# A change to a kernel

A Trainium2 kernel in Tile for eight cores. Each change is traced through the code before it is run; then its result is given, and at the end why.

## The inputs

From the reference program:

~~~python
D_MODEL = 2048
BATCH = 1
SEQ = 512
DEPTH = 1
CHUNK = 64
Q_BLOCK = 128
SB_HEADS = 8
SB_HEAD_DIM = 128
SB_WIDTH = SB_HEADS * SB_HEAD_DIM
SGU_GROUPS = 8
SGU_GROUP_DIM = 128
SGU_WIDTH = SGU_GROUPS * SGU_GROUP_DIM
SGU_LEN = 128
D_FF = 4 * D_MODEL
IN_COLS = 3 * SB_WIDTH + 2 * SGU_WIDTH + 2 * D_MODEL
EPS = 1e-6
kernel_name = "hybrid_stickbreak_sgu_block"
_drawn_inputs = setup_float32
def setup_float32(seed: int = 0) -> dict:
    key = jax.random.key(0)
    ks = jax.random.split(key, 16)
    f32 = jnp.float32
    nrm = lambda k, shape, s: jax.random.normal(k, shape, f32) * s
    return {
        "x": nrm(ks[0], (BATCH, SEQ, D_MODEL), 1.0),
        "g_mix": 1.0 + nrm(ks[1], (DEPTH, D_MODEL), 0.05),
        "w_in": nrm(ks[2], (DEPTH, D_MODEL, IN_COLS), D_MODEL ** -0.5),
        "g_q": 1.0 + nrm(ks[3], (DEPTH, SB_HEADS, SB_HEAD_DIM), 0.05),
        "g_k": 1.0 + nrm(ks[4], (DEPTH, SB_HEADS, SB_HEAD_DIM), 0.05),
        "sgu_ln_g": 1.0 + nrm(ks[5], (DEPTH, SGU_WIDTH), 0.05),
        "sgu_ln_b": nrm(ks[6], (DEPTH, SGU_WIDTH), 0.02),
        "w_spatial": nrm(ks[7], (DEPTH, SGU_GROUPS, SGU_LEN, SGU_LEN), SGU_LEN ** -0.5),
        "b_spatial": 1.0 + nrm(ks[8], (DEPTH, SGU_GROUPS, SGU_LEN), 0.05),
        "w_oa": nrm(ks[9], (DEPTH, SB_WIDTH, D_MODEL), SB_WIDTH ** -0.5),
        "w_ob": nrm(ks[10], (DEPTH, SGU_WIDTH, D_MODEL), SGU_WIDTH ** -0.5),
        "w_out": nrm(ks[11], (DEPTH, D_MODEL, D_MODEL), D_MODEL ** -0.5),
        "g_ff": 1.0 + nrm(ks[12], (DEPTH, D_MODEL), 0.05),
        "w_ff1": nrm(ks[13], (DEPTH, D_MODEL, D_FF), D_MODEL ** -0.5),
        "w_ff2": nrm(ks[14], (DEPTH, D_FF, D_MODEL), D_FF ** -0.5),
    }
def setup_float32(seed=0):
    import zlib
    import numpy as np
    out = dict(_drawn_inputs(seed))
    spreads = {}
    factors = {'g_q': 7.947, 'g_k': 7.617, 'sgu_ln_g': 3.799, 'sgu_ln_b': 8.0, 'b_spatial': 3.626}
    for name, (base, spread) in spreads.items():
        noise = np.random.default_rng([zlib.crc32(name.encode()), seed]).standard_normal(out[name].shape)
        drawn = base * np.exp(spread * noise) if base else spread * noise
        out[name] = __import__('jax').numpy.asarray(drawn.astype(out[name].dtype))
    for name, factor in factors.items():
        out[name] = (out[name] * factor).astype(out[name].dtype)
    return out
def setup_inputs():
    return {k: jnp.asarray(v).astype(jnp.bfloat16) for k, v in setup_float32(0).items()}
~~~

## The kernel

This version passes the check below.

~~~python
import concourse.bass as bass
from concourse import mybir
BF = mybir.dt.bfloat16
F32 = mybir.dt.float32
ALU = mybir.AluOpType
ACT = mybir.ActivationFunctionType
CORES = ("core_a", "core_b", "hbm")
GROUPS = [list(range(8))]
EPS = 1e-6
NEG = -30000.0
def input_shard_spec():
    return {
        "x": (None, None, CORES),
        "g_mix": (None, CORES),
        "g_q": (None, CORES, None),
        "g_k": (None, CORES, None),
        "sgu_ln_g": (None, CORES),
        "sgu_ln_b": (None, CORES),
        "w_spatial": (None, CORES, None, None),
        "b_spatial": (None, CORES, None),
        "w_oa": (None, None, CORES),
        "w_ob": (None, None, CORES),
        "w_out": (None, None, CORES),
        "g_ff": (None, CORES),
        "w_ff1": (None, None, CORES),
        "w_ff2": (None, None, CORES),
    }
def kernel(tc, ins, outs):
    nc = tc.nc
    PE, V, S, G, SP = nc.tensor, nc.vector, nc.scalar, nc.gpsimd, nc.sync
    out = outs[0]
    x = ins["x"]
    ET = mybir.EngineType
    DEP = mybir.DependencyInfo(mybir.DependencyClass.Sync, mybir.DependencyReason.DATA)
    with (
        tc.sbuf_pool(name="const", bufs=1) as cp,
        tc.sbuf_pool(name="acts", bufs=1) as ap_,
        tc.sbuf_pool(name="tmp", bufs=4) as tp,
        tc.psum_pool(name="mm", bufs=4) as mmp,
        tc.psum_pool(name="zz", bufs=2) as zzp,
        tc.psum_pool(name="sm", bufs=2) as smp,
        tc.manual_schedule(engines={ET.PE, ET.Activation, ET.DVE, ET.SP}),
    ):
        last = {}
        T = {}
        waiting = []
        def defer(n, fn):
            waiting.append([n, fn])
        def MM(*a, **k):
            last["pe"] = PE.matmul(*a, **k)
            for w in waiting:
                w[0] -= 1
            while waiting and waiting[0][0] <= 0:
                waiting.pop(0)[1]()
        def TR(*a):
            last["pe"] = PE.transpose(*a)
        def mm(dt=F32, shape=None):
            return mmp.tile(shape or [128, 512], dt, name="mm", tag="mm")
        def sm(shape, dt=F32):
            return smp.tile(shape, dt, name="sm", tag="sm")
        def A(i, shape, name):
            return ap_.tile(shape, BF, name=name, tag=f"A{i}")
        xo = ap_.tile([128, 4, 256], BF, name="xo")
        xr = x[0].rearrange("(t p) c -> p t c", p=128)
        S.dma_start(out=xo[:, 0:1], in_=xr[:, 0:1])
        S.dma_start(out=xo[:, 1:4], in_=xr[:, 1:4])
        pid = SP.partition_id()
        w_in = ins["w_in"]
        sp_loads = []
        def load_win(tile, c0, col, n):
            for kh in range(2):
                d = SP.dma_start(
                    out=tile[:, kh * 8:(kh + 1) * 8, c0:c0 + n],
                    in_=w_in[0, kh * 1024:(kh + 1) * 1024, bass.ds(pid * n + col, n)].rearrange("(k p) c -> p k c", p=128),
                )
                sp_loads.append(d)
        pc = cp.tile([128, 2], BF, name="pc")
        S.dma_start(out=pc[:], in_=ins["g_mix"][0, :].rearrange("(k p) -> p k", p=128))
        S.preload_act_table_set("gelu_and_others")
        stag2 = cp.tile([128, 128], BF, name="stag2")
        zer = cp.tile([128, 512], BF, name="zer")
        onesf = cp.tile([128, 128], F32, name="onesf")
        V.memset(onesf[:], 1.0)
        V.memset(zer[:], 0.0)
        identf = cp.tile([128, 128], F32, name="identf")
        G.affine_select(out=identf[:], in_=onesf[:], compare_op=ALU.is_equal, fill=0.0, base=0, pattern=[[-1, 128]], channel_multiplier=1)
        ident = cp.tile([128, 128], BF, name="ident")
        id_op = V.tensor_copy(ident[:], identf[:])
        mhalf = cp.tile([128, 4], F32, name="mhalf")
        V.memset(mhalf[:], -0.5)
        V.memset(stag2[:], 0.0)
        w_ga = A(4, [128, 16, 256], "w_ga")
        w_vv = A(5, [128, 16, 256], "w_vv")
        w_qk = A(6, [128, 16, 256], "w_qk")
        w_gb = A(7, [128, 16, 256], "w_gb")
        w_u = ap_.tile([128, 16, 128], BF, name="w_u", tag="G0")
        def load_ga(k0, k1):
            return SP.dma_start(
                out=w_ga[:, k0:k1, :],
                in_=w_in[0, k0 * 128:k1 * 128, bass.ds(pid * 256 + 5120, 256)].rearrange("(k p) c -> p k c", p=128),
            )
        load_ga(0, 8)
        load_ga(8, 12)
        def load_rest():
            first = len(sp_loads)
            load_win(w_qk, 0, 0, 128)
            load_win(w_qk, 128, 1024, 128)
            load_win(w_vv, 0, 2048, 128)
            load_win(w_vv, 128, 4096, 128)
            load_win(w_u, 0, 3072, 128)
            load_win(w_gb, 0, 7168, 256)
            tc.add_manual_dep(sp_loads[first].ins, last["pe"].ins.name, DEP, reason="the x exchange goes first")
        wsp = cp.tile([128, 128], BF, name="wsp")
        rows = cp.tile([128, 128], BF, name="rows")
        def load_small():
            for d_, s_ in (
                (stag2[0:1, :], ins["g_q"][0, :, :]),
                (stag2[1:2, :], ins["g_k"][0, :, :]),
                (stag2[2:3, :], ins["sgu_ln_g"][:, :]),
                (stag2[3:5, :], ins["g_ff"][0, :].rearrange("(k p) -> k p", p=128)),
                (wsp[:], ins["w_spatial"][0, 0, :, :]),
                (stag2[5:6, :], ins["sgu_ln_b"][:, :]),
                (rows[:], ins["b_spatial"][0, 0, :].partition_broadcast(128)),
            ):
                d = S.dma_start(out=d_, in_=s_)
                tc.add_manual_dep(d.ins, evs[3].ins.name, DEP, reason="the x exchange goes first")
        w_ab = ap_.tile([128, 2, 8, 256], BF, name="w_ab", tag="w_ab")
        w_ob, w_oa = w_ab[:, 0], w_ab[:, 1]
        w1 = [ap_.tile([128, 16, 256], BF, name=f"w1_{i}") for i in range(4)]
        w2 = [ap_.tile([128, 8, 2, 256], BF, name="w2_0")]
        queue = []
        def later(dst, src):
            queue.append((dst, src))
        def halves(tile, src, n):
            r = src.rearrange("(k p) c -> p k c", p=128)
            for kh in range(2):
                later(tile[:, kh * n:(kh + 1) * n, :], r[:, kh * n:(kh + 1) * n, :])
        halves(w_ob, ins["w_ob"][0], 4)
        halves(w_oa, ins["w_oa"][0], 4)
        def later_wo():
            T["w_o"] = ap_.tile([128, 16, 256], BF, name="w_o", tag="w_o")
            r_ = ins["w_out"][0].rearrange("(k p) c -> p k c", p=128)
            for kh in (1, 0):
                queue.insert(4, (T["w_o"][:, kh * 8:(kh + 1) * 8, :], r_[:, kh * 8:(kh + 1) * 8, :]))
        for i in range(4):
            halves(w1[i], ins["w_ff1"][0, :, i * 256:(i + 1) * 256], 8)
        def later_w2(i):
            for j in range(2):
                later(w2[i][:, :, j, :], ins["w_ff2"][0].rearrange("(r f j p) c -> p f j r c", r=8, f=4, j=2, p=128)[:, i, j])
        def pace(n=1):
            for _ in range(n):
                if queue:
                    dst, src = queue.pop(0)
                    d = SP.dma_start(out=dst, in_=src)
                    tc.add_manual_dep(d.ins, last["pe"].ins.name, DEP, reason="pace the weight loads")
        pc2 = cp.tile([128, 8], F32, name="pc2")
        gq = cp.tile([128, 1], F32, name="gq")
        trif = cp.tile([128, 128], F32, name="trif")
        tri = cp.tile([128, 128], BF, name="tri")
        mask = cp.tile([128, 384], BF, name="mask")
        nones = cp.tile([128, 128], BF, name="nones")
        epsc = cp.tile([128, 1], F32, name="epsc")
        nident = cp.tile([128, 128], BF, name="nident")
        onesm = cp.tile([128, 128], BF, name="onesm")
        gk, lng, gff, nlnb = pc2[:, 1:2], pc2[:, 2:3], pc2[:, 3:5], pc2[:, 6:7]
        G.affine_select(out=trif[:], in_=onesf[:], compare_op=ALU.is_ge, fill=0.0, base=0, pattern=[[-1, 128]], channel_multiplier=1)
        def warmup(warm, n):
            for _ in range(n):
                PE.matmul(warm[:], zer[:, 0:128], zer[:], start=True, stop=True)
        def more_consts():
            V.tensor_scalar(tri[:], trif[:], -1.0, None, ALU.mult)
            V.memset(mask[:, 128:256], 1.0)
            for c0 in (0, 256):
                V.tensor_scalar(mask[:, c0:c0 + 128], trif[:], -1.0, 1.0, ALU.mult, ALU.add)
            V.memset(epsc[:], EPS)
            V.memset(onesm[:], 1.0 / 128.0)
        cur = {}
        def open_group(outs_, n):
            cur["cm"] = tc.collective(replica_groups=GROUPS, shared_outs=outs_, sems=n)
            cur["cc"] = cur["cm"].__enter__()
            cur["i"] = 0
        def close_group():
            cur["cm"].__exit__(None, None, None)
        def allgather(dst, src, how="R p f -> S p R f"):
            cc, i = cur["cc"], cur["i"]
            cur["i"] += 1
            cc.remote_dma_broadcast_einops(dst, src, remote_sem=cc.sems[i], repeat=how)
            cc.wait_inc(cc.sems[i], 16, acquire=[dst])
        xT = [A(2, [128, 2, 8, 256], "xT0"), A(3, [128, 2, 8, 264], "xT1")]
        x_snd = ap_.tile([128, 1032], BF, name="x_snd", tag="xsnd")
        ssq = cp.tile([128, 4], F32, name="ssq")
        ssq_all = xT[1][:, 1, :, 256:264]
        r = cp.tile([128, 4], F32, name="r")
        rT = cp.tile([128, 512], F32, name="rT")
        def xk(h, k):
            return xT[h][:, :, k // 2, (k % 2) * 128:(k % 2) * 128 + 128]
        def xkt(tb, k):
            return xT[tb // 2][:, tb % 2, k // 2, (k % 2) * 128:(k % 2) * 128 + 128]
        def prep(tb):
            pt = mm(BF, [128, 2, 128])
            for m in range(2):
                TR(pt[:, m, :], xo[:, tb, m * 128:(m + 1) * 128], ident[:])
            d = V.tensor_tensor(x_snd[:, tb * 256:tb * 256 + 256].rearrange("p (m t) -> p m t", m=2), pt[:], pc[:].unsqueeze(2).to_broadcast([128, 2, 128]), ALU.mult)
            jk = tp.tile([128, 256], BF, name="jk0", tag="jk", bufs=2)
            S.activation(jk[:], xo[:, tb, :], ACT.Square, accum_out=ssq[:, tb:tb + 1])
            n = 256
            if tb == 3:
                n = 264
                V.tensor_copy(x_snd[:, 1024:1028], ssq[:])
                V.tensor_tensor(x_snd[:, 1028:1032], ssq[:], x_snd[:, 1024:1028], ALU.subtract)
            if tb < 2:
                for e in range(2):
                    allgather(xT[0][:, tb].rearrange("p r (m t) -> p r m t", m=2)[:, :, :, e * 64:e * 64 + 64],
                              x_snd[:, tb * 256:tb * 256 + 256].rearrange("p (m t) -> p m t", m=2)[:, :, e * 64:e * 64 + 64], "R p m t -> S p R m t")
            else:
                allgather(xT[1][:, tb - 2, :, 0:n], x_snd[:, tb * 256:tb * 256 + n])
            return d
        def stat():
            V.tensor_reduce(r[:], ssq_all.rearrange("p r (e t) -> p t r e", e=2), mybir.AxisListType.XY, ALU.add)
            V.tensor_scalar(r[:], r[:], 1.0 / 2048.0, EPS, ALU.mult, ALU.add)
            G.tensor_tensor(r[:], r[:], mhalf[:], ALU.pow)
        rd = [cp.tile([128, 2, 128], BF, name=f"rd{h}") for h in range(2)]
        def rdiag(h):
            for b in range(2):
                rc = r[:, 2 * h + b:2 * h + b + 1]
                V.tensor_scalar(rd[h][:, b], nident[:], rc, None, ALU.mult)
        def rbc(h):
            ps = sm([128, 256])
            MM(ps[:], nones[:], rd[h][:].rearrange("p a b -> p (a b)"), start=True, stop=True)
            V.tensor_copy(rT[:, hs(h)], ps[:])
        def hs(h):
            return slice(h * 256, h * 256 + 256)
        def rTb(h):
            return rT[:, hs(h)].unsqueeze(1).to_broadcast([128, 2, 256])
        def proj(ps, w, h, m):
            for k in range(16):
                MM(ps, w[:, k, m * 128:(m + 1) * 128], xk(h, k), start=(k == 0), stop=(k == 15))
        tga = ap_.tile([128, 2, 2, 256], F32, name="tga")
        tgb = ap_.tile([128, 2, 2, 256], F32, name="tgb")
        def gate_evac(ps, tg, h):
            V.tensor_tensor(tg[:, h], ps[:], rTb(h), ALU.mult)
        def gate_tanh(tg, h):
            S.activation(tg[:, h], tg[:, h], ACT.Tanh, scale=0.5)
        v_sb = ap_.tile([128, 4, 128], BF, name="v_sb")
        vg = ap_.tile([128, 4, 128], F32, name="vg")
        st = cp.tile([128, 4, 2], F32, name="st")
        def vv(tb):
            ps = mm(F32, [128, 256])
            for k in range(16):
                MM(ps[:], xkt(tb, k), w_vv[:, k, :], start=(k == 0), stop=(k == 15))
            S.mul(vg[:, tb, :], ps[:, 128:256], r[:, tb:tb + 1])
            V.tensor_scalar(v_sb[:, tb, :], ps[:, 0:128], r[:, tb:tb + 1], None, ALU.mult)
        def vgelu():
            for tb in range(4):
                S.activation(vg[:, tb, :], vg[:, tb, :], ACT.Gelu, accum_out=st[:, tb, 0:1])
                jk = tp.tile([128, 128], F32, name="jk", tag="jk", bufs=2)
                V.scalar_tensor_tensor(jk[:], vg[:, tb, :], 1.0, vg[:, tb, :], ALU.mult, ALU.mult, accum_out=st[:, tb, 1:2])
        st_all = cp.tile([128, 8, 8], F32, name="st_all")
        tot = cp.tile([128, 8], F32, name="tot")
        mom = cp.tile([128, 4], F32, name="mom")
        rstd = cp.tile([128, 4], F32, name="rstd")
        vn = ap_.tile([128, 4, 128], BF, name="vn")
        def ln_exchange():
            allgather(st_all[:], st[:].rearrange("p a b -> p (a b)"))
        def ln_stats():
            V.tensor_reduce(tot[:], st_all[:].rearrange("p r a -> p a r"), mybir.AxisListType.X, ALU.add)
            V.scalar_tensor_tensor(rstd[:], tot[:, 0:8:2], 1.0 / 1048576.0, tot[:, 0:8:2], ALU.mult, ALU.mult)
            V.scalar_tensor_tensor(rstd[:], tot[:, 1:8:2], 1.0 / 1024.0, rstd[:], ALU.mult, ALU.subtract)
            V.tensor_scalar(rstd[:], rstd[:], 0.0, EPS, ALU.max, ALU.add)
            G.tensor_tensor(rstd[:], rstd[:], mhalf[:], ALU.pow)
            V.tensor_scalar(mom[:], tot[:, 0:8:2], 1.0 / 1024.0, None, ALU.mult)
        def ln_apply():
            for tb in range(4):
                V.tensor_scalar(vn[:, tb, :], vg[:, tb, :], mom[:, tb:tb + 1], rstd[:, tb:tb + 1], ALU.subtract, ALU.mult)
        wT = cp.tile([128, 128], BF, name="wT")
        bias2 = cp.tile([128, 128], F32, name="bias2")
        def spatial_consts():
            ps = sm([128, 128], BF)
            TR(ps[:], stag2[:], ident[:])
            V.tensor_copy(pc2[:], ps[:, 0:8])
            V.tensor_scalar(gq[:], pc2[:, 0:1], 128.0 ** -0.5, None, ALU.mult)
            V.tensor_scalar(nlnb, pc2[:, 5:6], -1.0, None, ALU.mult)
        def spatial_consts1():
            ps = sm([128, 128], BF)
            TR(ps[:], wsp[:], ident[:])
            V.tensor_copy(wT[:], ps[:])
            V.memset(wT[64:128, 0:64], 0.0)
        def spatial_consts2():
            ps = sm([128, 128])
            MM(ps[:], nones[:], wT[:], start=True, stop=True)
            V.scalar_tensor_tensor(bias2[:], ps[:], nlnb, rows[:], ALU.mult, ALU.add)
        qn = ap_.tile([128, 512], BF, name="qn")
        kn = ap_.tile([128, 512], BF, name="kn")
        qs = [None, None]
        sq = [None, None]
        facs = [None, None]
        def qk_evac(h, ps):
            qs[h] = tp.tile([128, 2, 256], F32, name="qs", tag="f2")
            V.tensor_tensor(qs[h][:], ps[:], rTb(h), ALU.mult)
            sq[h] = tp.tile([128, 512], BF, name="sq", tag="b1", bufs=6)
            S.activation(sq[h][:], qs[h][:].rearrange("p a b -> p (a b)"), ACT.Square)
        def qk_norm(h):
            ms = sm([128, 512])
            MM(ms[:], onesm[:], sq[h][:], start=True, stop=True)
            fac = facs[h] = tp.tile([128, 2, 256], F32, name="fac", tag="f2")
            facf = fac[:].rearrange("p a b -> p (a b)")
            S.activation(facf, ms[:], ACT.Ln, bias=epsc[:, 0:1])
            S.activation(facf, facf, ACT.Exp, scale=-0.5)
        def qk_scale(h):
            fac = facs[h]
            V.scalar_tensor_tensor(qn[:, hs(h)], qs[h][:, 0, :], gq[:, 0:1], fac[:, 0, :], ALU.mult, ALU.mult)
            V.scalar_tensor_tensor(kn[:, hs(h)], qs[h][:, 1, :], gk, fac[:, 1, :], ALU.mult, ALU.mult)
        ug = ap_.tile([128, 512], F32, name="ug")
        def uproj(h):
            ps = mm(F32, [128, 256])
            proj(ps[:], w_u, h, 0)
            V.tensor_tensor(ug[:, hs(h)], ps[:], rT[:, hs(h)], ALU.mult)
        def ugelu():
            S.activation(ug[:], ug[:], ACT.Gelu)
        o_snd = ap_.tile([128, 2, 256], BF, name="o_snd")
        s_snd = ap_.tile([128, 512], BF, name="s_snd")
        def sgu(b):
            h, e = b // 2, b % 2
            if e == 0:
                T["sg"] = sm([128, 2, 128])
            ps = T["sg"]
            MM(ps[:, e, :], vn[:, b, :], wT[:], start=True, stop=True)
            if e == 1:
                t1 = tp.tile([128, 2, 128], F32, name="t1", tag="f1", bufs=2)
                V.scalar_tensor_tensor(t1[:], ps[:], lng, bias2[:].unsqueeze(1).to_broadcast([128, 2, 128]), ALU.mult, ALU.add)
                V.tensor_tensor(s_snd[:, hs(h)], t1[:].rearrange("p a b -> p (a b)"), ug[:, hs(h)], ALU.mult)
                allgather(T["s_all"][:, h], s_snd[:, hs(h)])
        class Att:
            def __init__(self, h):
                self.h, self.nb = h, 2 * h + 2
                self.width = [512] * h + [384]
                self.hi, self.at, self.z, self.m, self.sp = [], [], [], [], []
                self.cols = []
                for sb in range(self.nb):
                    t0 = 128 if sb == self.nb - 1 else 0
                    self.cols.append((sb // 2, (sb % 2) * 256, 256 - t0, t0))
            def scores(self, p):
                h = self.h
                if h == 0:
                    zt = mm()
                else:
                    zt = zzp.tile([128, 512], F32, name="zz", tag="zz")
                self.z.append(zt)
                for sb in (2 * p, 2 * p + 1):
                    _, c0, n, t0 = self.cols[sb]
                    first = sb % 2 == 0
                    MM(zt[:, c0:c0 + n], kn[:, sb * 128:(sb + 1) * 128], qn[:, h * 256 + t0:h * 256 + 256], start=first, stop=True, skip_group_check=True)
            def soft_a(self, p):
                w, z = self.width[p], self.z[p]
                m = tp.tile([128, 512], F32, name="att_m", tag="f2")
                V.tensor_scalar(m[:, 0:w], z[:, 0:w], 30.0, None, ALU.min)
                S.activation(m[:, 0:w], m[:, 0:w], ACT.Exp)
                S.activation(m[:, 0:w], m[:, 0:w], ACT.Ln, bias=1.0)
                self.m.append(m)
            def soft_b(self, p):
                w, z, m = self.width[p], self.z[p], self.m[p]
                sp = tp.tile([128, 512], F32, name="att_sp", tag="f2")
                V.tensor_tensor(sp[:, 0:w], m[:, 0:w], z[:, 0:w], ALU.max)
                a = tp.tile([128, 512], BF, name="att_hi", tag="b1", bufs=6)
                if p == self.h:
                    V.tensor_tensor(a[:, 0:w], sp[:, 0:w], mask[:], ALU.mult)
                else:
                    V.tensor_copy(a[:, 0:w], sp[:, 0:w])
                self.hi.append(a)
                self.sp.append(sp)
            def soft_c(self, p):
                w = self.width[p]
                G.tensor_tensor(self.m[p][:, 0:w], self.sp[p][:, 0:w], self.hi[p][:, 0:w], ALU.subtract)
                if p == self.h:
                    d = self.m[p][:].rearrange("p (b c) -> p b c", b=2)[:, :, 0:128]
                    G.affine_select(out=d, in_=d, compare_op=ALU.is_ge, fill=-NEG, base=-1, pattern=[[0, 2], [1, 128]], channel_multiplier=-1)
            def sums(self):
                a = self.sm = tp.tile([128, 512], BF, name="att_sm", tag="b1", bufs=6)
                lo, hi = self.hi
                V.tensor_copy(a[:, 0:128], hi[:, 0:128])
                V.tensor_tensor(a[:, 128:256], hi[:, 128:256], hi[:, 256:384], ALU.add)
                V.tensor_tensor(a[:, 256:512], a[:, 0:256], lo[:, 256:512], ALU.add)
            def tails(self):
                nb, cols = self.nb, self.cols
                for sb in range(nb - 1, -1, -1):
                    p, c0, n, t0 = cols[sb]
                    zt = self.z[p]
                    MM(zt[:, c0:c0 + n], tri[:], self.hi[p][:, c0:c0 + n], start=False, stop=sb == nb - 1, skip_group_check=True)
                    if sb < nb - 2:
                        o_ = 256 * (nb - 3 - sb)
                        MM(zt[:, c0:c0 + n], nones[:], self.sm[:, o_:o_ + 256], start=False, stop=True, skip_group_check=True)
                    for s2 in range(sb + 1, nb) if sb >= nb - 2 else ():
                        p2, c2, n2, t2 = cols[s2]
                        d = t2 - t0
                        MM(zt[:, c0 + d:c0 + d + n2], nones[:], self.hi[p2][:, c2:c2 + n2], start=False, stop=s2 == nb - 1, skip_group_check=True)
                    if sb % 2 == 0:
                        w = self.width[p]
                        a = tp.tile([128, 512], BF, name="att_a", tag="at", bufs=2)
                        m = self.m[p]
                        V.tensor_tensor(m[:, 0:w], zt[:, 0:w], m[:, 0:w], ALU.subtract)
                        S.activation(a[:, 0:w], m[:, 0:w], ACT.Exp)
                        self.at.insert(0, a)
            def values(self):
                h = self.h
                po = sm([128, 256])
                for sb, (p, c0, n, t0) in enumerate(self.cols):
                    MM(po[:, t0:256], v_sb[:, sb, :], self.at[p][:, c0:c0 + n], start=(sb == 0), stop=(sb == self.nb - 1))
                V.tensor_copy(o_snd[:, h, :], po[:])
                allgather(T["o_all"][:, h], o_snd[:, h, :])
        m_snd = ap_.tile([128, 2, 2, 256], BF, name="m_snd")
        m_all = [None, None]
        def merge_a(h):
            pa = mm(F32, [128, 2, 256])
            for m in range(2):
                for k in range(8):
                    MM(pa[:, m, :], w_oa[:, k, m * 128:(m + 1) * 128], T["o_all"][:, h, k, :], start=(k == 0), stop=(k == 7))
            V.scalar_tensor_tensor(tga[:, h], tga[:, h], 1.0, pa[:], ALU.add, ALU.mult)
        def merge_b(h):
            for m in range(2):
                pb = mm(F32, [128, 256])
                for k in range(8):
                    MM(pb[:], w_ob[:, k, m * 128:(m + 1) * 128], T["s_all"][:, h, k, :], start=(k == 0), stop=(k == 7))
                tb_ = tp.tile([128, 256], F32, name="mb", tag="f1", bufs=2)
                V.scalar_tensor_tensor(tb_[:], tgb[:, h, m, :], 1.0, pb[:], ALU.add, ALU.mult)
                V.tensor_tensor(m_snd[:, h, m, :], tb_[:], tga[:, h, m, :], ALU.add)
                allgather(m_all[h][:, m], m_snd[:, h, m, :])
        xn = ap_.tile([128, 4, 256], BF, name="xn")
        g_all = [None, None]
        sx = cp.tile([128, 4], F32, name="sx")
        sx_all = cp.tile([128, 8, 4], F32, name="sx_all")
        rr2 = cp.tile([128, 4], F32, name="rr2")
        def wout(h):
            def send(b):
                tb = 2 * h + b
                pt = sm([128, 2, 128], BF)
                for m in range(2):
                    TR(pt[:, m, :], xn[:, tb, m * 128:(m + 1) * 128], ident[:])
                V.tensor_tensor(T["g_snd"][:, tb], pt[:], gff.unsqueeze(2).to_broadcast([128, 2, 128]), ALU.mult)
                allgather(g_all[h][:, b], T["g_snd"][:, tb].rearrange("p a b -> p (a b)"))
                if tb == 3:
                    allgather(sx_all[:], sx[:])
                    close_group()
            for b in range(2):
                tb = 2 * h + b
                ps = mm(F32, [128, 256])
                n = 0
                for m in range(2):
                    for rk in range(8):
                        MM(ps[:], m_all[h][:, m, rk, b * 128:(b + 1) * 128], T["w_o"][:, rk * 2 + m, :], start=(n == 0), stop=(n == 15))
                        n += 1
                V.scalar_tensor_tensor(xn[:, tb, :], ps[:], 0.5, xo[:, tb, :], ALU.mult, ALU.add)
                jk = tp.tile([128, 256], BF, name="jk2", tag="jk", bufs=2)
                S.activation(jk[:], xn[:, tb, :], ACT.Square, accum_out=sx[:, tb:tb + 1])
                defer(8, lambda b=b: send(b))
        def ff_scale():
            V.tensor_reduce(rr2[:], sx_all[:].rearrange("p r t -> p t r"), mybir.AxisListType.X, ALU.add)
            V.tensor_scalar(rr2[:], rr2[:], 1.0 / 2048.0, EPS, ALU.mult, ALU.add)
            V.reciprocal(rr2[:], rr2[:])
        act_tag = [[2, 3, 4, 5], [6, 7, 0, 1]]
        act_all = [None, None]
        def ff1(h):
            for fp in range(4):
                ps = mm(F32, [128, 2, 2, 128])
                for j in range(2):
                    for k in range(16):
                        MM(ps[:, j], w1[fp][:, k, j * 128:(j + 1) * 128],
                           g_all[h][:, :, k // 2, (k % 2) * 128:(k % 2) * 128 + 128], start=(k == 0), stop=(k == 15))
                if h == 0 and fp == 0:
                    for hh in range(2):
                        act_all[hh] = [A(act_tag[hh][f], [128, 8, 512], f"act{hh}{f}") for f in range(4)]
                    open_group([a[:] for hh in range(2) for a in act_all[hh]], 8)
                a = tp.tile([128, 512], BF, name="ft", tag="ft", bufs=3)
                pf = ps[:].rearrange("p a b c -> p (a b c)")
                rl = tp.tile([128, 512], F32, name="rl", tag="f2")
                S.activation(rl[:], pf, ACT.Relu)
                V.tensor_tensor(a[:], rl[:], pf, ALU.mult)
                allgather(act_all[h][fp][:], a[:])
                yield fp
        y_snd = ap_.tile([128, 4, 256], BF, name="y_snd")
        def ff2(tb):
            h, b = tb // 2, tb % 2
            if tb == 0:
                for hh in range(2):
                    full[hh] = ap_.tile([128, 2, 2048], BF, name=f"full{hh}", tag=("G0", "o_all")[hh])
                open_group([f[:] for f in full], 7)
            f = full[h][:, b, :].rearrange("p (r c) -> p r c", r=8)
            o = out[0, tb * 128:(tb + 1) * 128, :].rearrange("p (r c) -> p r c", r=8)
            for c0, c1 in (((0, 256),) if tb < 3 else ((0, 64), (64, 128), (128, 208), (208, 256))):
                ps = mm(F32, [128, c1 - c0])
                n = 0
                for fp in range(4):
                    for rk in range(8):
                        for j in range(2):
                            MM(ps[:], act_all[h][fp][:, rk, j * 256 + b * 128:j * 256 + b * 128 + 128], w2[fp][:, rk, j, c0:c1], start=(n == 0), stop=(n == 63))
                            n += 1
                V.scalar_tensor_tensor(y_snd[:, tb, c0:c1], ps[:], rr2[:, tb:tb + 1], xn[:, tb, c0:c1], ALU.mult, ALU.add)
                allgather(f[:, :, c0:c1], y_snd[:, tb, c0:c1])
                for r0, r1 in ((0, 8),) if c1 < 256 or 0 < tb < 3 else ((0, 4), (4, 8)):
                    SP.dma_start(out=o[:, r0:r1, c0:c1], in_=f[:, r0:r1, c0:c1])
        full = [None, None]
        T["o_all"] = ap_.tile([128, 2, 8, 256], BF, name="o_all", tag="o_all")
        T["s_all"] = ap_.tile([128, 2, 8, 256], BF, name="s_all", tag="s_all")
        open_group([xT[0][:], xT[1][:]], 6)
        warm = zzp.tile([128, 512], F32, name="warm", tag="zz")
        warmup(warm, 4)
        evs = [prep(tb) for tb in range(4)]
        close_group()
        d = load_ga(12, 16)
        tc.add_manual_dep(d.ins, evs[0].ins.name, DEP, reason="the first x exchange goes first")
        load_small()
        warmup(warm, 9)
        V.memset(nones[:], -1.0)
        V.tensor_scalar(nident[:], identf[:], -1.0, None, ALU.mult)
        more_consts()
        stat()
        rdiag(0)
        rdiag(1)
        pg = [mm(F32, [128, 2, 256]) for _ in range(2)]
        steps = [(tb, e * 64, 64, 0, 12) for tb in range(2) for e in range(2)]
        steps += [(0, 0, 128, 12, 16), (1, 0, 128, 12, 16), (2, 0, 128, 0, 16), (3, 0, 128, 0, 16)]
        for i, (tb, t0, n, k0, k1) in enumerate(steps):
            for m in range(2):
                for k in range(k0, k1):
                    c0 = (tb % 2) * 128 + t0
                    MM(pg[m][:, tb // 2, c0:c0 + n], w_ga[:, k, m * 128:(m + 1) * 128], xkt(tb, k)[:, t0:t0 + n],
                       start=(i == 0 and k == 0), stop=(k == 15), skip_group_check=True)
                    if i == 0 and m == 0 and k == 0:
                        load_rest()
        def evac():
            rbc(0)
            rbc(1)
            for m in range(2):
                V.tensor_tensor(tga[:, :, m, :], pg[m][:], rT[:].rearrange("p (h t) -> p h t", h=2), ALU.mult)
                S.activation(tga[:, :, m, :], tga[:, :, m, :], ACT.Tanh, scale=0.5)
        ps = mm(F32, [128, 2, 256])
        ps2 = mm(F32, [128, 2, 256])
        defer(4, evac)
        proj(ps[:, 0, :], w_qk, 0, 0)
        proj(ps2[:, 0, :], w_qk, 1, 0)
        S.preload_act_table_set("natural_log_exp_and_others")
        for h in range(2):
            m_all[h] = A(h, [128, 2, 8, 256], f"m_all{h}")
        open_group([T["o_all"][:], T["s_all"][:], st_all[:], m_all[0][:], m_all[1][:]], 9)
        defer(4, spatial_consts)
        defer(10, spatial_consts1)
        proj(ps[:, 1, :], w_qk, 0, 1)
        qk_evac(0, ps)
        defer(13, lambda: qk_norm(0))
        spatial_consts2()
        later_wo()
        proj(ps2[:, 1, :], w_qk, 1, 1)
        pace(4)
        qk_evac(1, ps2)
        qk_scale(0)
        att = [Att(0), Att(1)]
        defer(12, lambda: qk_norm(1))
        vv(0)
        pace(2)
        qk_scale(1)
        att[0].scores(0)
        att[0].soft_a(0)
        att[0].soft_b(0)
        vv(1)
        pace(2)
        att[1].scores(0)
        att[1].soft_a(0)
        att[0].soft_c(0)
        att[1].scores(1)
        att[1].soft_a(1)
        att[1].soft_b(0)
        def mid():
            att[0].tails()
            att[1].soft_b(1)
            att[1].sums()
            att[1].soft_c(1)
            att[1].soft_c(0)
        defer(22, mid)
        vv(2)
        pace(1)
        defer(43, att[0].values)
        vv(3)
        defer(31, att[1].tails)
        S.preload_act_table_set("gelu_and_others")
        vgelu()
        ln_exchange()
        S.preload_act_table_set("natural_log_exp_and_others")
        uproj(0)
        uproj(1)
        S.preload_act_table_set("gelu_and_others")
        ugelu()
        ln_stats()
        defer(25, att[1].values)
        ps = mm(F32, [128, 2, 256])
        pace(1)
        proj(ps[:, 0, :], w_gb, 0, 0)
        pace(1)
        ln_apply()
        proj(ps[:, 1, :], w_gb, 0, 1)
        gate_evac(ps, tgb, 0)
        gate_tanh(tgb, 0)
        ps = mm(F32, [128, 2, 256])
        for b in range(4):
            defer(8 + 2 * b, lambda b=b: sgu(b))
        proj(ps[:, 0, :], w_gb, 1, 0)
        proj(ps[:, 1, :], w_gb, 1, 1)
        gate_evac(ps, tgb, 1)
        gate_tanh(tgb, 1)
        pace(1)
        merge_a(0)
        merge_b(0)
        merge_a(1)
        pace(1)
        for h in range(2):
            g_all[h] = ap_.tile([128, 2, 8, 256], BF, name=f"g_all{h}", tag=("G0", "o_all")[h])
        merge_b(1)
        close_group()
        open_group([g_all[0][:], g_all[1][:], sx_all[:]], 5)
        T["g_snd"] = ap_.tile([128, 4, 2, 128], BF, name="g_snd", tag="xsnd")
        wout(0)
        wout(1)
        w2.append(ap_.tile([128, 8, 2, 256], BF, name="w2_1", tag="w_ab"))
        w2.append(ap_.tile([128, 8, 2, 256], BF, name="w2_2", tag="s_all"))
        w2.append(ap_.tile([128, 8, 2, 256], BF, name="w2_3", tag="w_o"))
        for i in range(4):
            later_w2(i)
        for h in range(2):
            for fp in ff1(h):
                if h == 0:
                    pace(3 if fp == 0 else 2)
        close_group()
        assert not queue, len(queue)
        ff_scale()
        for tb in range(4):
            ff2(tb)
        close_group()
~~~

## The check

Each version is built for the chip and then run in the instruction-level simulator with its race detector on. The run must end, and the outputs must be finite and agree with the reference within bounds. A version can fail by a data race, a semaphore race, a deadlock, NaN or inf, wrong values, a read of memory that it has not written, or a refusal by the build. The simulator fills memory that was never written with NaN and refuses most reads of bytes that still belong to an earlier tile. Tile gives a tile its slot at its first write; tiles of one tag take their slots in the order in which the code first writes them, while other ready work may be reordered; a deadlock over slots is found when the kernel is built.

## Change 1, to the kernel above

~~~diff
--- before.py
+++ after.py
@@ -65,6 +65,7 @@
         S.dma_start(out=xo[:, 0:1], in_=xr[:, 0:1])
         S.dma_start(out=xo[:, 1:4], in_=xr[:, 1:4])
         pid = SP.partition_id()
+        pid_v = V.partition_id()
         w_in = ins["w_in"]
         sp_loads = []
         def load_win(tile, c0, col, n):
@@ -89,18 +90,20 @@
         mhalf = cp.tile([128, 4], F32, name="mhalf")
         V.memset(mhalf[:], -0.5)
         V.memset(stag2[:], 0.0)
-        w_ga = A(4, [128, 16, 256], "w_ga")
+        w_ga = A(4, [128, 14, 256], "w_ga")
         w_vv = A(5, [128, 16, 256], "w_vv")
         w_qk = A(6, [128, 16, 256], "w_qk")
         w_gb = A(7, [128, 16, 256], "w_gb")
         w_u = ap_.tile([128, 16, 128], BF, name="w_u", tag="G0")
-        def load_ga(k0, k1):
-            return SP.dma_start(
-                out=w_ga[:, k0:k1, :],
-                in_=w_in[0, k0 * 128:k1 * 128, bass.ds(pid * 256 + 5120, 256)].rearrange("(k p) c -> p k c", p=128),
+        w_own = cp.tile([128, 2, 256], BF, name="w_own")
+        def load_ga(dst, row):
+            SP.dma_start(
+                out=dst,
+                in_=w_in[0, bass.ds(row, 256), bass.ds(pid * 256 + 5120, 256)].rearrange("(k p) c -> p k c", p=128),
             )
-        load_ga(0, 8)
-        load_ga(8, 12)
+        load_ga(w_own[:], pid * 256)
+        for j in range(7):
+            load_ga(w_ga[:, 2 * j:2 * j + 2, :], 1792 - ((pid + (8 - j)) % 8 + 7) // 8 * ((7 - j) * 256))
         def load_rest():
             first = len(sp_loads)
             load_win(w_qk, 0, 0, 128)
@@ -186,21 +189,35 @@
             cur["i"] += 1
             cc.remote_dma_broadcast_einops(dst, src, remote_sem=cc.sems[i], repeat=how)
             cc.wait_inc(cc.sems[i], 16, acquire=[dst])
-        xT = [A(2, [128, 2, 8, 256], "xT0"), A(3, [128, 2, 8, 264], "xT1")]
+        xT = [A(2, [128, 4, 8, 128], "xT0"), A(3, [128, 2, 8, 264], "xT1")]
         x_snd = ap_.tile([128, 1032], BF, name="x_snd", tag="xsnd")
         ssq = cp.tile([128, 4], F32, name="ssq")
         ssq_all = xT[1][:, 1, :, 256:264]
         r = cp.tile([128, 4], F32, name="r")
         rT = cp.tile([128, 512], F32, name="rT")
         def xk(h, k):
-            return xT[h][:, :, k // 2, (k % 2) * 128:(k % 2) * 128 + 128]
+            w = 64 * (h + 1)
+            return xT[h][:, :, k // 2, (k % 2) * w:(k % 2) * w + w]
+        x_tok = ap_.tile([128, 2, 16, 128], BF, name="x_tok")
+        def token_major():
+            for tb in range(2):
+                for e in range(2):
+                    V.tensor_copy(x_tok[:, tb, :, e * 64:e * 64 + 64], xT[0][:, 2 * tb + e].rearrange("p r (m t) -> p (r m) t", m=2))
         def xkt(tb, k):
-            return xT[tb // 2][:, tb % 2, k // 2, (k % 2) * 128:(k % 2) * 128 + 128]
+            if tb < 2:
+                return x_tok[:, tb, k, :]
+            return xT[1][:, tb - 2, k // 2, (k % 2) * 128:(k % 2) * 128 + 128]
         def prep(tb):
             pt = mm(BF, [128, 2, 128])
             for m in range(2):
                 TR(pt[:, m, :], xo[:, tb, m * 128:(m + 1) * 128], ident[:])
-            d = V.tensor_tensor(x_snd[:, tb * 256:tb * 256 + 256].rearrange("p (m t) -> p m t", m=2), pt[:], pc[:].unsqueeze(2).to_broadcast([128, 2, 128]), ALU.mult)
+            dst = x_snd[:, tb * 256:tb * 256 + 256]
+            g = pc[:].unsqueeze(2).to_broadcast([128, 2, 128])
+            if tb < 2:
+                d = V.tensor_tensor(dst.rearrange("p (e m t) -> p m e t", e=2, m=2), pt[:].rearrange("p m (e t) -> p m e t", e=2),
+                                    g.rearrange("p m (e t) -> p m e t", e=2), ALU.mult)
+            else:
+                d = V.tensor_tensor(dst.rearrange("p (m t) -> p m t", m=2), pt[:], g, ALU.mult)
             jk = tp.tile([128, 256], BF, name="jk0", tag="jk", bufs=2)
             S.activation(jk[:], xo[:, tb, :], ACT.Square, accum_out=ssq[:, tb:tb + 1])
             n = 256
@@ -210,8 +227,8 @@
                 V.tensor_tensor(x_snd[:, 1028:1032], ssq[:], x_snd[:, 1024:1028], ALU.subtract)
             if tb < 2:
                 for e in range(2):
-                    allgather(xT[0][:, tb].rearrange("p r (m t) -> p r m t", m=2)[:, :, :, e * 64:e * 64 + 64],
-                              x_snd[:, tb * 256:tb * 256 + 256].rearrange("p (m t) -> p m t", m=2)[:, :, e * 64:e * 64 + 64], "R p m t -> S p R m t")
+                    i = 2 * tb + e
+                    allgather(xT[0][:, i], x_snd[:, i * 128:i * 128 + 128])
             else:
                 allgather(xT[1][:, tb - 2, :, 0:n], x_snd[:, tb * 256:tb * 256 + n])
             return d
@@ -500,32 +517,41 @@
         full = [None, None]
         T["o_all"] = ap_.tile([128, 2, 8, 256], BF, name="o_all", tag="o_all")
         T["s_all"] = ap_.tile([128, 2, 8, 256], BF, name="s_all", tag="s_all")
+        V.memset(nones[:], -1.0)
+        V.tensor_scalar(nident[:], identf[:], -1.0, None, ALU.mult)
+        more_consts()
         open_group([xT[0][:], xT[1][:]], 6)
         warm = zzp.tile([128, 512], F32, name="warm", tag="zz")
         warmup(warm, 4)
         evs = [prep(tb) for tb in range(4)]
         close_group()
-        d = load_ga(12, 16)
-        tc.add_manual_dep(d.ins, evs[0].ins.name, DEP, reason="the first x exchange goes first")
         load_small()
-        warmup(warm, 9)
-        V.memset(nones[:], -1.0)
-        V.tensor_scalar(nident[:], identf[:], -1.0, None, ALU.mult)
-        more_consts()
+        warmup(warm, 2)
+        pg = [mm(F32, [128, 2, 256]) for _ in range(2)]
+        for h in range(2):
+            for m in range(2):
+                for kk in range(2):
+                    w = 64 * (h + 1)
+                    own = x_snd[:, h * 512:h * 512 + 512].rearrange("p (i m t) -> p m i t", m=2, t=w)
+                    MM(pg[m][:, h, :], w_own[:, kk, m * 128:(m + 1) * 128], own[:, kk], start=(h == 0 and kk == 0), stop=False, skip_group_check=True)
+        warmup(warm, 2)
+        me = bass.ds(pid_v, 1)
+        pieces = [(xT[0][:, i], 0, i * 64, 64) for i in range(4)] + [(xT[1][:, b, :, 0:256], 1, b * 128, 128) for b in range(2)]
+        for p_, _, _, _ in pieces:
+            V.tensor_copy(p_[:, me], p_[:, 7:8])
         stat()
         rdiag(0)
         rdiag(1)
-        pg = [mm(F32, [128, 2, 256]) for _ in range(2)]
-        steps = [(tb, e * 64, 64, 0, 12) for tb in range(2) for e in range(2)]
-        steps += [(0, 0, 128, 12, 16), (1, 0, 128, 12, 16), (2, 0, 128, 0, 16), (3, 0, 128, 0, 16)]
-        for i, (tb, t0, n, k0, k1) in enumerate(steps):
+        for i, (p_, h, c0, n) in enumerate(pieces):
             for m in range(2):
-                for k in range(k0, k1):
-                    c0 = (tb % 2) * 128 + t0
-                    MM(pg[m][:, tb // 2, c0:c0 + n], w_ga[:, k, m * 128:(m + 1) * 128], xkt(tb, k)[:, t0:t0 + n],
-                       start=(i == 0 and k == 0), stop=(k == 15), skip_group_check=True)
+                for k in range(14):
+                    MM(pg[m][:, h, c0:c0 + n], w_ga[:, k, m * 128:(m + 1) * 128], p_[:, k // 2, (k % 2) * n:(k % 2) * n + n],
+                       start=False, stop=(k == 13), skip_group_check=True)
                     if i == 0 and m == 0 and k == 0:
                         load_rest()
+            for j in {4: range(4), 5: range(4, 6)}.get(i, ()):
+                q = pieces[j]
+                V.tensor_copy(q[0][:, me], x_snd[:, (q[1] * 256 + q[2]) * 2:(q[1] * 256 + q[2] + q[3]) * 2].unsqueeze(1))
         def evac():
             rbc(0)
             rbc(1)
@@ -544,6 +570,7 @@
         defer(4, spatial_consts)
         defer(10, spatial_consts1)
         proj(ps[:, 1, :], w_qk, 0, 1)
+        token_major()
         qk_evac(0, ps)
         defer(13, lambda: qk_norm(0))
         spatial_consts2()
~~~

### Trace

1. The hunks in order.
 a. `pid_v = V.partition_id()`: a DVE register.
 b. `w_ga` becomes [128,14,256] (tag A4). New `w_own` [128,2,256] BF in `cp`. `load_ga(dst,row)` runs eight times on SP with dynamic rows.
 c. `xT[0]` becomes [128,4,8,128] (A2). `xk` and `xkt` change. New `x_tok` [128,2,16,128] BF in `ap_`, with `token_major`. `prep` writes `x_snd` as (e m t) for tb<2.
 d. The four half-block gathers use contiguous pieces, on sems 0..3.
 e. Constants move ahead of the exchange. The late `load_ga(12,16)` and its manual dep go. `pg` (two mm banks) is filled by own-slice matmuls, then by six pieces. DVE copies overwrite slot `me` of `xT` and restore it later. Warmup 9 becomes 2+2.
 f. `token_major()` follows the second `proj` of `w_qk`.

2. Weight rows. For j the row is `1792 - ((pid + (8 - j)) % 8 + 7) // 8 * ((7 - j) * 256)`.
 pid=3, j=0: (11%8+7)//8 = 10//8 = 1, row 1792-1792 = 0. j=3: (8%8+7)//8 = 0, row 1792. j=6: (5%8+7)//8 = 1, row 1792-256 = 1536.
 Slot j therefore holds rank j, except slot pid, which holds rank 7. For pid=7 no j yields zero, and `w_own` carries rows 1792..2047. The largest row is 1792, so 1792+256 = 2048 stays in bounds. Whether the expression class takes every operator is not printed.

3. Does x match those rows? `V.tensor_copy(p_[:, me], p_[:, 7:8])` puts rank 7's x in slot me, and `for k in range(14)` reads slots 0..6. With the own slice, all eight ranks count once. For pid=7 the copy is onto itself, with identical addresses. Both sides are [128,1,128] or [128,1,256].

4. Own matmuls. `x_snd` for tb=1, e=1 lies at 256+128 = 384, as (m,t) with t=64. `own` at h=0 is "(i m t)" with t=64, i=4, so it reads piece 3 at 384. At h=1, t=128 and i=2, based at 512. Token order is i*w+t, which matches `pg[m][:, h, :]`. `prep`'s output has three free dims (m,e,t), and `g` splits a zero-step dim the same way. These agree.

5. PSUM bits. `pg[m]` is 2*256*4 = 2048 bytes, one bank. `start` is true only at h=0, kk=0, clearing the bank's bits. h=1, kk=0 then meets clear bits and overwrites, as the Trainium skill's PSUM page gives for a matmul without `first_mm`; kk=1 adds. The pieces all use `start=False`, so they add. No second clear occurs. The mm tag has 4 slots: four `pt`, then two `pg`, whose slots are freed by `prep`'s V reads. `ps` and `ps2` take the other two. No cycle appears.

6. Can the DVE writes to `xT` race the arrival? `cc.wait_inc(cc.sems[i], 16, acquire=[dst])` names each dst, and the copies access those tiles. Six increments streams on six sems: 4+2 = 6, matching `open_group(..., 6)`. The gather's self-write to slot me is inside the same acquired dst.

7. Restoration. After i=4, pieces 0..3 are restored from `x_snd[:, (q[1]*256+q[2])*2 : ...]`: piece 3 gives 384:512. After i=5, piece 4 gives 512:768 and piece 5 gives 768:1024. The PE reads of a piece precede its restore in the code and are tracked on the tile. `proj(ps[:, 0, :], w_qk, 0, 0)` comes after the restores, so it reads own x again. The ssq columns 256:264 are outside `0:256`, so `stat` sees received values.

8. `xk(0,k)` has w=64: [128,4,64] is 256 tokens. `token_major` reads "p r (m t)" as 16 blocks of 64 and writes `x_tok[:, tb, :, e*64:...]`. All four writes precede `vv(0)`, the first `xkt` reader. `x_tok` is fully written before it is read.

9. Constants. `nones`, `nident` and `more_consts` now precede `prep` on DVE. They need only `identf` and `trif`, written by G from `onesf`, whose memset is earlier. `load_small` still depends on `evs[3]`, which exists. The removed dep was only a pacing edge for a load that is gone.

10. Space: `w_own` adds 1024 bytes and `x_tok` adds 2*16*128*2 = 8192. Shrinking `w_ga` frees nothing, because tag A4 still holds an `act` tile of 8*512*2 = 8192. Is there room for 9216 bytes? Sum per partition, small tiles padded to 32.
 `cp` before: `zer` 1024, `rT` 2048, `rd` 1024, `mask` 768; `onesf`, `identf`, `trif`, `bias2` 4*512 = 2048; `stag2`, `ident`, `wsp`, `rows`, `tri`, `nones`, `nident`, `onesm`, `wT`, `st_all` 10*256 = 2560; `sx_all` 128; thirteen small ones 416. Total 10016.
 `ap_` before: A0..A7 8*8192+256 = 65792 (A3 holds 8448); `w1` 32768; G0, `w_ab`, `w2_0`, `w_o`, `o_all`, `s_all` 6*8192 = 49152; `tga`, `tgb` 8192; `xsnd` 2080; `xo`, `vg`, `ug`, `m_snd`, `xn`, `y_snd` 6*2048 = 12288; `v_sb`, `vn`, `qn`, `kn`, `o_snd`, `s_snd` 6*1024 = 6144. Total 176416.
 `tmp`: jk 2*512, f2 4*2048, b1 6*1024, f1 2*1024, at 2*1024, ft 3*1024: 22528.

11. Before: 10016+176416+22528 = 208960. After: 218176. The Trainium skill's SBUF page gives 224 KiB active less 16 KiB of DMA-descriptor scratch, about 208 KiB = 212992. The earlier version fits with 4032 bytes left; the new one is over by 5184.
 Could tags overlap in time? All three pools open in one `with` and stay open to the end, and in this kernel slots are shared only by tag. `x_tok` and `w_own` carry no shared tag. Padding cannot reclaim 5 KiB. What remains uncertain is the word "about" in the limit: a carveout smaller by over 5 KiB would let it fit.

12. Forecast. The dataflow holds: rotation, written bits, restore order and semaphore counts all close, and the riskiest new access, the dynamic write to slot `me`, is covered by `acquire=[dst]`. Met first, and on every schedule, is the allocation: `x_tok` needs 8192 bytes where 4032 remained. The likely result is a refusal by the build for lack of SBUF.

Verdict before the run: the build refuses it (chance of passing: 27 in 100).

### Result

The version was refused by the build.

~~~text
ValueError: Not enough space for pool "tmp" with 22 kb per partition, max_allocated=0 in MemoryType.SB. There was 16.78125 kb per partition left
Pool allocated at kernel.py:45
~~~

## Trying a fix

Steps 10 and 11 found this: pool "tmp" needs 22 kb and 16.78125 kb is left, 5344 bytes short. Untagged `x_tok` sets it off. A repair must free that much; tag A4 idles between `w_ga`'s last matmul and `act02`.

~~~diff
--- before.py
+++ after.py
@@ -199,5 +199,5 @@
             w = 64 * (h + 1)
             return xT[h][:, :, k // 2, (k % 2) * w:(k % 2) * w + w]
-        x_tok = ap_.tile([128, 2, 16, 128], BF, name="x_tok")
+        x_tok = A(4, [128, 2, 16, 128], "x_tok")
         def token_major():
             for tb in range(2):
~~~

Sharing A4 returns 8192 bytes, so about 2848 remain after "tmp". `token_major` first writes the slot after the last `w_ga` matmul in code order, and `vv(1)` reads it last, long before `act02` arrives, so no slot cycle appears. The risk is what the refusal hid: the dynamic row expressions, or the dynamic copies into slot `me` under the race detector. Steps 2 to 7 found these sound, so a pass is likelier. Chance of passing: 79 in 100.

The patched version passed the check.

The pass confirms that `x_tok` fits on tag A4, with 2848 bytes spare by recount; the patched version was not run on a chip. The patch cures the fault for the check and gives up no part of the change. `token_major()` already followed `w_ga`'s last matmul, through the restores after piece 5. The forecast's "Steps 2 to 7 found these sound" is too wide: step 2 left the row operators open. The 16.78125 kb and the 5344 bytes come from the message; steps 10 and 11 found the same lack of room, but put it at 5184 bytes.

## Why change 1 failed

The deciding rule is how Tile allocates: a tag's slot is as large as its largest tile, and pools that are open together add up. The build's refusal agrees with it; the usable figure of about 208 KiB is from the Trainium skill's SBUF page. Before the change nothing but 3872 spare bytes protected these lines, enough for `w_own` but not for `x_tok` on a slot of its own.

On a chip. The build refuses this version, so no program exists and nothing reaches a chip.

The trace in hindsight. The forecast before the run was right, and steps 10 and 11 decided it. The tile sums recount, but two figures miss the message by 160 bytes. Step 11's "over by 5184" should be 5344, since 22528 - 17184 = 5344. Step 11's "fits with 4032 bytes left", repeated in step 12 as "where 4032 remained", should be 3872. The printed lines do not show where the 160 go; the limit taken was only "about 208 KiB". The doubt that a smaller carveout might let it fit is settled by the refusal.

Step 1f miscounts: `token_major()` follows the third `proj` of `w_qk`, `proj(ps[:, 1, :], w_qk, 0, 1)`, not the second; the verdict does not rest on it.

Step 2 left open whether the row expression takes every operator. The patched version keeps it, so the build accepts it. It also keeps the dynamic slot copies, the restores and the PSUM bits that steps 3 to 8 traced, and passes.

To carry over. When a change adds a tile on a tag of its own, enlarges the largest tile of a tag or raises `bufs`, add up all open pools per partition, and credit a shrunken tile only down to the largest other tile of its tag. A new tile with a short life can take a tag's slot between the last use of the tile before it and the first write of the tile after it.
